# A change to a kernel

A Trainium2 kernel in Tile for eight cores. Each change is traced through the code before it is run; then its result is given, and at the end why.

## The inputs

From the reference program:

~~~python
D_MODEL = 1024
BATCH = 1
SEQ = 256
DEPTH = 2
D_MIX = D_MODEL
CONV_DIM = D_MIX // 4
CONV_K = 3
MLA_HEADS = 8
MLA_NOPE = 64
MLA_ROPE = 32
MLA_V = 64
MLA_Q_RANK = 384
MLA_KV_RANK = 256
LRU_DIM = D_MIX // 4
LRU_BLOCKS = 4
LRU_BW = LRU_DIM // LRU_BLOCKS
LRU_CONV_K = 4
LRU_C = 8.0
ROPE_THETA = 10000.0
Q_BLOCK = 128
D_FF = 3584
N_EXPERTS = 8
TOP_K = 2
N_DENSE = (DEPTH + 1) // 2
N_MOE = DEPTH // 2
DN_ALPHA = (2.0 * DEPTH) ** 0.25
DN_BETA = (8.0 * DEPTH) ** -0.25
LN_EPS = 1e-5
RMS_EPS = 1e-6
IN_SPLITS = (CONV_DIM, CONV_DIM, CONV_DIM, MLA_Q_RANK, MLA_KV_RANK, MLA_ROPE, LRU_DIM, LRU_DIM)
D_IN = sum(IN_SPLITS)
MIX_SPLITS = (CONV_DIM, MLA_HEADS * MLA_V, LRU_DIM)
kernel_name = "hymba_style_conv_mla_rglru_moe_encoder"
~~~

The reference program's inputs, by name, type and shape, before any split over the cores:

~~~text
x: bfloat16 [1, 256, 1024]
ln_in_g: bfloat16 [1024]
ln_in_b: bfloat16 [1024]
w_in: bfloat16 [2, 1024, 1952]
conv_w: bfloat16 [2, 3, 256]
q_norm_g: bfloat16 [2, 384]
w_uq: bfloat16 [2, 384, 768]
kv_norm_g: bfloat16 [2, 256]
w_ukv: bfloat16 [2, 256, 1024]
lru_conv_w: bfloat16 [2, 4, 256]
lru_conv_b: bfloat16 [2, 256]
lru_wa: bfloat16 [2, 2, 4, 64, 64]
lru_ba: bfloat16 [2, 2, 256]
lru_wi: bfloat16 [2, 2, 4, 64, 64]
lru_bi: bfloat16 [2, 2, 256]
lru_lam: bfloat16 [2, 2, 256]
mix_norm_g: bfloat16 [2, 1024]
w_out: bfloat16 [2, 1024, 1024]
ln1_g: bfloat16 [2, 1024]
ln1_b: bfloat16 [2, 1024]
dense_w_gate: bfloat16 [1, 1024, 3584]
dense_w_up: bfloat16 [1, 1024, 3584]
dense_w_down: bfloat16 [1, 3584, 1024]
moe_w_router: bfloat16 [1, 1024, 8]
moe_w_gate: bfloat16 [1, 8, 1024, 3584]
moe_w_up: bfloat16 [1, 8, 1024, 3584]
moe_w_down: bfloat16 [1, 8, 3584, 1024]
ln2_g: bfloat16 [2, 1024]
ln2_b: bfloat16 [2, 1024]
~~~

## The kernel

This version passes the check below.

~~~python
import ml_dtypes
import numpy as np
from concourse import bass, mybir
F32 = mybir.dt.float32
F16 = mybir.dt.float16
BF16 = mybir.dt.bfloat16
I32 = mybir.dt.int32
ALU = mybir.AluOpType
AF = mybir.ActivationFunctionType
AX = mybir.AxisListType
GROUPS = [list(range(8))]
ALL8 = ("core_a", "core_b", "hbm")
ALPHA = float((2.0 * 2) ** 0.25)
SCALE = float(96 ** -0.5)
def input_shard_spec():
    return {
        "x": (None, ALL8, None),
        "conv_w": (None, None, ALL8),
        "w_uq": (None, None, ALL8),
        "w_ukv": (None, None, ALL8),
        "lru_wa": (None, None, ("core_a", "core_b"), None, "hbm"),
        "lru_wi": (None, None, ("core_a", "core_b"), None, "hbm"),
        "lru_ba": (None, None, ALL8),
        "lru_bi": (None, None, ALL8),
        "lru_lam": (None, None, ALL8),
        "dense_w_gate": (None, None, ALL8),
        "dense_w_up": (None, None, ALL8),
        "dense_w_down": (None, ALL8, None),
        "moe_w_gate": (None, ALL8, None, None),
        "moe_w_up": (None, ALL8, None, None),
        "moe_w_down": (None, ALL8, None, None),
    }
def _consts():
    c = np.zeros((128, 1280), np.float32)
    c[:, 0:128] = 1.0 / 1024
    c[:, 128:256] = 1.0
    g = c[:, 256:384]
    g[0:64, 0:64] = 1.0 / 512
    g[64:96, 64:96] = 1.0 / 256
    g[96:128, 96:128] = 1.0 / 256
    c[:, 384:512] = np.arange(128, dtype=np.float32)[None, :]
    c[:, 512:640] = (np.arange(128)[:, None] < np.arange(128)[None, :]).astype(np.float32)
    pos = np.arange(256, dtype=np.float32)
    inv = np.float32(10000.0) ** (-np.arange(0, 32, 2, dtype=np.float32) / np.float32(32))
    ang = (pos[:, None] * inv[None, :]).astype(np.float32)
    cos, sin = np.cos(ang).T, np.sin(ang).T
    cc, ss = np.concatenate([cos, cos], 0), np.concatenate([-sin, sin], 0)
    c[0:32, 640:896], c[32:64, 640:896] = cc, ss
    c[64:96, 640:896] = cc * np.float32(SCALE)
    c[64:96, 896:1152] = ss * np.float32(SCALE)
    c[:, 1152:1280] = (np.arange(128)[:, None] // 4 == np.arange(128)[None, :] // 4) / 1024.0
    h = np.eye(128).astype(np.float16)
    return c, h, np.eye(128).astype(ml_dtypes.bfloat16)
def kernel(tc, ins, outs):
    nc = tc.nc
    V, S, G, T, Q = nc.vector, nc.scalar, nc.gpsimd, nc.tensor, nc.sync
    out = outs[0]
    cnp, hnp, bnp = _consts()
    cdr = nc.inline_tensor(cnp, "k_const_f32")
    hdr = nc.inline_tensor(hnp, "k_const_f16")
    bdr = nc.inline_tensor(bnp, "k_const_bf16")
    pid = Q.partition_id()
    own32 = pid * 32
    oth32 = (pid // 2) * 64 + (32 - (pid % 2) * 32)
    def sync_dep(a, b):
        tc.add_manual_dep(
            a.ins, b.ins.name,
            mybir.DependencyInfo(mybir.DependencyClass.Sync, mybir.DependencyReason.DATA),
            reason="pacing",
        )
    from contextlib import ExitStack
    with ExitStack() as es:
        wp = es.enter_context(tc.sbuf_pool(name="wp", bufs=1))
        cp = es.enter_context(tc.sbuf_pool(name="cp", bufs=1))
        bk = es.enter_context(tc.sbuf_pool(name="bk", bufs=1))
        pp = es.enter_context(tc.psum_pool(name="pp", bufs=8))
        def ps(dt=F32, n=512):
            return pp.tile([128, n], dt, name="psb", tag="psb")
        mxs = ExitStack()
        wk = mxs.enter_context(tc.sbuf_pool(name="mx", bufs=1))
        def r128(ap):
            return ap.rearrange("(k c) -> k c", c=128)
        xin = cp.tile([32, 1024], BF16, name="xin")
        Q.dma_start(out=xin[:], in_=ins["x"][0])
        identb = cp.tile([128, 128], BF16, name="identb")
        Q.dma_start(out=identb[:], in_=bdr[:, :])
        cones = cp.tile([128, 128], F32, name="cones")
        S.dma_start(out=cones[:], in_=cdr[:, 0:128])
        pr0 = cp.tile([16, 128], BF16, name="pr0")
        S.dma_start(out=pr0[0:8, :], in_=r128(ins["ln_in_g"][:]))
        S.dma_start(out=pr0[8:16, :], in_=r128(ins["ln_in_b"][:]))
        identh = cp.tile([128, 128], F16, name="identh")
        cf = cp.tile([128, 512], F32, name="cf")
        rope = wk.tile([128, 512], F32, name="rope")
        ropeo = wk.tile([64, 32], F32, name="ropeo")
        pr = cp.tile([128, 128], BF16, name="pr")
        pr2 = cp.tile([48, 128], BF16, name="pr2")
        epsb = cp.tile([128, 3], F32, name="epsb")
        for i, v in enumerate((1e-5, 1e-6, 1e-18)):
            V.memset(epsb[:, i:i + 1], v)
        V.memset(pr[:], 0.0)
        V.memset(pr2[:], 0.0)
        state = {"gate": None}
        def gate(inst):
            state["gate"] = inst
        def ld(out_ap, in_ap, q=None):
            d = (q or Q).dma_start(out=out_ap, in_=in_ap)
            if state["gate"] is not None:
                sync_dep(d, state["gate"])
            return d
        W = [dict() for _ in range(2)]
        def load_lat(l):
            win = ins["w_in"][l].rearrange("(k p) c -> p k c", p=128)
            W[l]["lat"] = []
            for i in range(2):
                t = wp.tile([128, 4, 704], BF16, name="lat%d_%d" % (l, i), tag="D%d" % (3 + i))
                ld(t[:, :, 0:672], win[:, 4 * i:4 * i + 4, 768:1440], Q)
                G.tensor_copy(t[:, :, 672:688], t[:, :, 656:672])
                G.tensor_copy(t[:, :, 688:704], t[:, :, 640:656])
                W[l]["lat"].append(t)
        def load_mixer(l, mid=None):
            w = W[l]
            win = ins["w_in"][l].rearrange("(k p) c -> p k c", p=128)
            z = w["z"] = wk.tile([128, 8, 224], BF16, name="z%d" % l)
            for j, o in ((4, own32 + 1696), (6, oth32 + 1696), (0, own32), (1, own32 + 256), (2, own32 + 512), (3, own32 + 1440)):
                if j == 2 and mid:
                    mid()
                ld(z[:, :, 32 * j:32 * j + 32], win[:, :, bass.ds(o, 32)])
            uq_ = w["uq"] = wk.tile([128, 3, 128], BF16, name="uq%d" % l)
            ld(uq_[:, :, 0:96], ins["w_uq"][l].rearrange("(k p) c -> p k c", p=128))
            w["ukv"] = wk.tile([128, 2, 128], BF16, name="ukv%d" % l)
            ld(w["ukv"][:], ins["w_ukv"][l].rearrange("(k p) c -> p k c", p=128))
            hb = (pid % 2) * 32
            for nm in ("lru_wa", "lru_wi"):
                t = wk.tile([96, 2, 32], BF16, name=nm + str(l))
                w[nm] = t
                G.memset(t[:], 0.0)
                src = ins[nm][l, :, 0].rearrange("d r c -> r d c")
                ld(t[0:32], src[bass.ds(hb, 32)])
                ld(t[64:96], src[bass.ds(32 - hb, 32)])
            G.tensor_copy(z[:, :, 160:192], z[:, :, 128:160])
            G.tensor_copy(uq_[:, :, 96:112], uq_[:, :, 80:96])
            G.tensor_copy(uq_[:, :, 112:128], uq_[:, :, 64:80])
        def load_wout(l, halves=(0, 1), mid=None):
            wo = ins["w_out"][l]
            W[l].setdefault("out", [])
            for i in halves:
                t = wp.tile([128, 4, 1024], BF16, name="wout%d_%d" % (l, i), tag="D%d" % (5 + i))
                W[l]["out"].append(t)
                if i == 0 and mid:
                    mid(t)
                    continue
                ld(t[0:64], wo[256 + 256 * i:512 + 256 * i].rearrange("(r p) d -> p r d", p=64))
                ld(t[64:96], wo[128 * i:128 * i + 128].rearrange("(r p) d -> p r d", p=32))
                ld(t[96:128], wo[768 + 128 * i:896 + 128 * i].rearrange("(r p) d -> p r d", p=32))
        load_lat(0)
        for j, o in ((0, own32), (2, oth32)):
            lcw_ = ins["lru_conv_w"][:, :, :].rearrange("l k c -> (l k) c")
            Q.dma_start(out=pr2[0:8, 32 * j:32 * j + 32], in_=lcw_[:, bass.ds(o, 32)])
            Q.dma_start(out=pr2[8:10, 32 * j:32 * j + 32], in_=ins["lru_conv_b"][:, bass.ds(o, 32)])
        Q.dma_start(out=ropeo[:], in_=cdr[0:64, bass.ds(own32 + 640, 32)])
        for j, nm in enumerate(("lru_ba", "lru_bi", "lru_lam")):
            G.dma_start(out=pr2[10 + 2 * j:12 + 2 * j, 0:64], in_=ins[nm][:, :, :].rearrange("l d c -> l (d c)"))
        G.dma_start(out=pr2[16:22, 64:96], in_=ins["conv_w"][:, :, :].rearrange("l k c -> (l k) c"))
        G.dma_start(out=pr2[32:38, :], in_=ins["q_norm_g"][:, :].rearrange("l (k c) -> (l k) c", c=128))
        G.dma_start(out=pr2[38:42, :], in_=ins["kv_norm_g"][:, :].rearrange("l (k c) -> (l k) c", c=128))
        def late_params():
            for i, nm in enumerate(("ln1_g", "ln1_b", "ln2_g", "ln2_b")):
                ld(pr[16 + 16 * i:32 + 16 * i, :], ins[nm][:, :].rearrange("l (k c) -> (l k) c", c=128))
            for l in range(2):
                mg = ins["mix_norm_g"][l]
                rows = pr[90 + 8 * l:98 + 8 * l, :]
                ld(rows[:, 0:64], mg[256:768].rearrange("(r c) -> r c", c=64))
                ld(rows[:, 64:96], mg[0:256].rearrange("(r c) -> r c", c=32))
                ld(rows[:, 96:128], mg[768:1024].rearrange("(r c) -> r c", c=32))
        def transpose_params():
            pt_ps = ps(BF16, 1024)
            T.transpose(pt_ps[0:128, 0:128], pr[:], identb[:])
            V.tensor_copy(pt[:], pt_ps[:, 0:128])
        wr = cp.tile([128, 8, 8], BF16, name="wr")
        qmask = cp.tile([128, 128], F32, name="qmask")
        gq = cp.tile([128, 256], BF16, name="gq")
        bq = cp.tile([128, 256], BF16, name="bq")
        gsrc = ins["moe_w_gate"][0, 0].rearrange("(k p) c -> p k c", p=128)
        usrc = ins["moe_w_up"][0, 0].rearrange("(k p) c -> p k c", p=128)
        dsrc = ins["moe_w_down"][0, 0].rearrange("(j p) c -> p j c", p=128)
        dg = wp.tile([128, 8, 448], BF16, name="dg", tag="D0")
        du = wp.tile([128, 8, 448], BF16, name="du", tag="D1")
        dd = wp.tile([112, 4, 1024], BF16, name="dd", tag="D2")
        mg_t, mu_t = {}, {}
        def load_ff(which, j, pool=None):
            ts, src, nm = ((mg_t, gsrc, "mg"), (mu_t, usrc, "mu"))[which]
            t = (pool or wp).tile([128, 8, 512], BF16, name="%s%d" % (nm, j))
            ts[j] = t
            for hf in range(2):
                ld(t[:, 4 * hf:4 * hf + 4, :], src[:, 4 * hf:4 * hf + 4, 512 * j:512 * j + 512])
        pt = cp.tile([128, 128], F32, name="pt")
        pt2 = cp.tile([128, 48], F32, name="pt2")
        pin = cp.tile([128, 16], F32, name="pin")
        x0 = wk.tile([128, 8, 32], F32, name="x0", tag="uu")
        def load_x0():
            xp_ = ps(BF16, 1024)
            for k in range(8):
                T.transpose(xp_[:, 32 * k:32 * k + 32], xin[:, 128 * k:128 * k + 128], identb[0:32, 0:32])
            V.tensor_copy(x0[:].rearrange("p k t -> p (k t)"), xp_[:, 0:256])
        def load_pin(after):
            pp_ = ps(BF16, 1024)
            T.transpose(pp_[:, 0:16], pr0[:], identb[0:16, 0:16])
            order(S.copy(pin[:], pp_[:, 0:16]), after)
        def params(mm, dve):
            order(V.tensor_copy(pr2[0:10, 32:64], pr2[0:10, 0:32]), dve)
            pt_ps = ps(BF16, 1024)
            order(T.transpose(pt_ps[0:128, 0:48], pr2[:], identb[0:48, 0:48]), mm)
            V.tensor_copy(pt2[:], pt_ps[:, 0:48])
        LN_EPS, RMS_EPS, TINY = (epsb[:, i:i + 1] for i in range(3))
        table = {"ins": None}
        def order(a, b):
            tc.add_manual_dep(
                a.ins, b.ins.name,
                mybir.DependencyInfo(mybir.DependencyClass.NoSync, mybir.DependencyReason.DATA),
                reason="activation table order",
            )
        def use_table(name, after=()):
            p = S.preload_act_table_set(name)
            for a in after:
                order(p, a)
            if table["ins"] is not None:
                order(p, table["ins"])
            table["ins"] = p
        def act(*a, **k):
            i = S.activation(*a, **k)
            if table["ins"] is not None:
                order(i, table["ins"])
            return i
        def power(dst, src, eps, p, scale=1.0):
            act(dst, src, AF.Ln, bias=eps, scale=scale)
            return act(dst, dst, AF.Exp, scale=p)
        LNT, TANHT = "natural_log_exp_and_others", "exp_and_others"
        use_table(LNT)
        ones_d = cones[:]
        ones1, gmask, iota, tri = (cf[:, 128 * i:128 * i + 128] for i in range(4))
        cosT, sinT = rope[64:96, 0:256], rope[64:96, 256:512]
        coso, sino = ropeo[0:32, :], ropeo[32:64, :]
        sp = cp.tile([64, 8], F32, name="sp")
        def decay_rates():
            lam = pt2[0:64, 14:16]
            nl, e, w1, d1, ln, mk = (cp.tile([64, 2], F32, name="sp%d" % i) for i in range(6))
            S.activation(nl[:], lam, AF.Abs)
            act(e[:], nl[:], AF.Exp, scale=-1.0)
            V.tensor_scalar(out=w1[:], in0=e[:], scalar1=1.0, scalar2=None, op0=ALU.add)
            V.tensor_scalar(out=d1[:], in0=w1[:], scalar1=1.0, scalar2=None, op0=ALU.subtract)
            V.tensor_scalar(out=mk[:], in0=d1[:], scalar1=0.0, scalar2=None, op0=ALU.is_equal)
            last = act(ln[:], w1[:], AF.Ln)
            V.tensor_add(ln[:], ln[:], mk[:])
            V.tensor_add(d1[:], d1[:], mk[:])
            V.reciprocal(d1[:], d1[:])
            V.tensor_mul(ln[:], ln[:], d1[:])
            V.tensor_mul(ln[:], ln[:], e[:])
            V.tensor_scalar(out=nl[:], in0=lam, scalar1=-1.0, scalar2=0.0, op0=ALU.mult, op1=ALU.max)
            V.tensor_add(ln[:], ln[:], nl[:])
            V.tensor_scalar(out=sp[:, 0:2], in0=ln[:], scalar1=2.0, scalar2=None, op0=ALU.mult)
            V.tensor_scalar(out=sp[:, 6:8], in0=ln[:], scalar1=-4.0, scalar2=None, op0=ALU.mult)
            V.tensor_scalar(out=sp[:, 2:6], in0=pt2[0:64, 10:14], scalar1=0.5, scalar2=None, op0=ALU.mult)
            return last
        xall = cp.tile([128, 8, 256], F16, name="xall", tag="ex0")
        lall = wk.tile([128, 8, 384], F16, name="lall")
        yall = wk.tile([128, 8, 32], F32, name="yall")
        def xchg(dst, src, stream, **kw):
            with tc.collective(replica_groups=GROUPS, shared_outs=[dst[:]], sems=1, stream=stream) as cc:
                inc = cc.remote_dma_broadcast_einops(dst[:], src[:], remote_sem=cc.sems[0], **kw)
                cc.wait_inc(cc.sems[0], inc, acquire=[dst[:]])
        def bc(ap, shape, axis):
            return ap.unsqueeze(axis).to_broadcast(shape)
        def layer_norm(r, g, b, nm, then=None, planes=None, mid=None):
            st = bk.tile([128, 2, 32], F32, name="ln_st")
            sq = bk.tile([128, 8, 32], F32, name="ln_sq")
            sqi = S.activation(sq[:], r[:], AF.Square)
            if mid:
                mid(sqi)
            V.tensor_reduce(out=st[:, 0, :], in_=r[:].rearrange("p k t -> p t k"), axis=AX.X, op=ALU.add)
            V.tensor_reduce(out=st[:, 1, :], in_=sq[:].rearrange("p k t -> p t k"), axis=AX.X, op=ALU.add)
            p_ = ps()
            T.matmul(p_[:, 0:64], ones_d, st[:].rearrange("p a t -> p (a t)"), start=True, stop=True)
            m2 = bk.tile([128, 2, 32], F32, name="ln_m2")
            S.activation(m2[:, 0], p_[:, 0:32], AF.Square)
            V.tensor_tensor(m2[:, 1], p_[:, 32:64], m2[:, 0], ALU.subtract)
            rs = bk.tile([128, 32], F32, name="ln_rs")
            last = power(rs[:], m2[:, 1], LN_EPS, -0.5)
            if then:
                use_table(then, [last])
            c = bk.tile([128, 8, 32], F32, name="ln_c")
            sh = [128, 8, 32]
            V.tensor_tensor(c[:], r[:], bc(p_[:, 0:32], sh, 1), ALU.subtract)
            V.tensor_tensor(c[:], c[:], bc(g, sh, 2), ALU.mult)
            V.tensor_tensor(c[:], c[:], bc(rs[:], sh, 1), ALU.mult)
            xh = bk.tile([128, 8, 32], F16, name="xh", bufs=2)
            state["ln"] = V.tensor_tensor(xh[:], c[:], bc(b, sh, 2), ALU.add)
            if planes is None:
                xo = bk.tile([128, 8, 32], F32, name="x_" + nm, tag="xres", bufs=2)
                G.tensor_tensor(xo[:], c[:], bc(b, sh, 2), ALU.add)
                return xo, xh
            xo = bk.tile([128, 8, 32], F32, name="x_" + nm, tag="xres", bufs=2)
            V.tensor_tensor(xo[:], c[:], bc(b, sh, 2), ALU.add)
            return xo, xh
        def mixer(l, x, xh, after_x, after_l, after_y, pre=None):
            w = W[l]
            xchg(xall, xh[:].rearrange("p k t -> p (k t)"), "x", repeat="R p f -> S p R f")
            xl = wk.tile([128, 8, 32], F16, name="xl")
            gate(state["ln"])
            after_x()
            xli = V.tensor_sub(xl[:], x[:], xh[:])
            lp = ps()
            for b in range(6):
                m = 128 if b < 5 else 64
                n = 0
                for pl in (xh, xl):
                    for k in range(8):
                        li = T.matmul(lp[0:m, 32 * b:32 * b + 32], w["lat"][k // 4][:, k % 4, 128 * b:128 * b + m], pl[:, k, :], start=(n == 0), stop=(n == 15))
                        n += 1
            if l == 0:
                params(li, xli)
            st = wk.tile([128, 2, 32], F32, name="lat_st")
            sq = wk.tile([128, 5, 32], F32, name="lat_sq", tag="uu")
            lpv = lp[:, 0:192].rearrange("p (b t) -> p b t", b=6)
            S.activation(sq[:, 0:3], lpv[:, 0:3], AF.Square, scale=float((1024 / 384) ** 0.5))
            S.activation(sq[:, 3:5], lpv[:, 3:5], AF.Square, scale=2.0)
            V.tensor_reduce(out=st[:, 0, :], in_=sq[:, 0:3].rearrange("p k t -> p t k"), axis=AX.X, op=ALU.add)
            V.tensor_reduce(out=st[:, 1, :], in_=sq[:, 3:5].rearrange("p k t -> p t k"), axis=AX.X, op=ALU.add)
            p_ = ps()
            T.matmul(p_[:, 0:64], ones_d, st[:].rearrange("p a t -> p (a t)"), start=True, stop=True)
            rs = wk.tile([128, 2, 32], F32, name="lat_rs")
            last = [power(rs[:].rearrange("p a t -> p (a t)"), p_[:, 0:64], RMS_EPS, -0.5)]
            if pre:
                last.append(pre())
            use_table(TANHT, last)
            ln_ = wk.tile([128, 6, 32], F32, name="lat_n", tag="rt")
            sh = [128, 3, 32]
            V.tensor_tensor(ln_[:, 0:3], lpv[:, 0:3], bc(pt2[:, 32 + 3 * l:35 + 3 * l], sh, 2), ALU.mult)
            sh2 = [128, 2, 32]
            V.tensor_tensor(ln_[:, 3:5], lpv[:, 3:5], bc(pt2[:, 38 + 2 * l:40 + 2 * l], sh2, 2), ALU.mult)
            V.memset(ln_[:, 5, :], 0.0)
            kr = wk.tile([32, 2, 32], F32, name="kr")
            V.tensor_tensor(kr[:, 0], lp[0:32, 160:192], coso, ALU.mult)
            V.tensor_tensor(kr[:, 1], lp[32:64, 160:192], sino, ALU.mult)
            V.tensor_add(ln_[0:32, 5], kr[:, 0], kr[:, 1])
            V.tensor_tensor(ln_[:, 0:3], ln_[:, 0:3], bc(rs[:, 0], sh, 1), ALU.mult)
            V.tensor_tensor(ln_[:, 3:5], ln_[:, 3:5], bc(rs[:, 1], sh2, 1), ALU.mult)
            lw = wk.tile([128, 2, 6, 32], F16, name="lw")
            V.tensor_copy(lw[:, 0], ln_[:])
            lwi = V.tensor_sub(lw[:, 1], ln_[:], lw[:, 0])
            xchg(lall, lw[:].rearrange("p a b t -> p (a b t)"), "l", repeat="R p f -> S p R f")
            gate(lwi)
            after_l()
            lv = lall[:].rearrange("p r (a b t) -> p r a b t", a=2, b=6)
            zA, zB = ps(), ps()
            for k in range(8):
                T.matmul(zB[0:96, 0:256], w["z"][:, k, 128:224], xall[:, :, 32 * k:32 * k + 32], start=(k == 0), stop=(k == 7))
            for k in range(8):
                T.matmul(zA[:, 0:256], w["z"][:, k, 0:128], xall[:, :, 32 * k:32 * k + 32], start=(k == 0), stop=(k == 7))
            Y = wk.tile([128, 256], F32, name="Y")
            t1, t2, t3, t4, t5, t6 = (wk.tile([128, 260], F32, name="mt%d" % i) for i in range(6))
            xp = wk.tile([96, 260], F32, name="xp")
            V.memset(xp[:, 0:1], 0.0)
            V.memset(xp[:, 257:260], 0.0)
            S.copy(xp[:, 1:257], zB[0:96, 0:256])
            xc = wk.tile([96, 256], F32, name="xc")
            xc16 = wk.tile([96, 256], F16, name="xc16")
            V.tensor_scalar(out=xc[:], in0=xp[:, 0:256], scalar1=pt2[0:96, 4 * l:4 * l + 1], scalar2=pt2[0:96, 8 + l:9 + l], op0=ALU.mult, op1=ALU.add)
            for k in range(1, 4):
                V.scalar_tensor_tensor(out=xc[:], in0=xp[:, k:k + 256], scalar=pt2[0:96, 4 * l + k:4 * l + k + 1], in1=xc[:], op0=ALU.mult, op1=ALU.add)
            S.copy(xc16[:], xc[:])
            gp = ps()
            T.matmul(gp[0:64, 0:256], w["lru_wa"][:].rearrange("p d c -> p (d c)"), xc16[:], start=True, stop=True)
            T.matmul(gp[0:64, 256:512], w["lru_wi"][:].rearrange("p d c -> p (d c)"), xc16[:], start=True, stop=True)
            ta, ti, sv, aa, sq2 = (t[0:64, 0:256] for t in (t1, t2, t3, t5, t6))
            uu = wk.tile([64, 256], F32, name="uu", tag="uu")
            th = [act(ta, gp[0:64, 0:256], AF.Tanh, scale=0.5, bias=sp[:, 2 + l:3 + l])]
            th += [act(sv, ta, AF.Tanh, scale=sp[:, l:l + 1], bias=sp[:, l:l + 1])]
            th += [act(ti, gp[0:64, 256:512], AF.Tanh, scale=0.5, bias=sp[:, 4 + l:5 + l])]
            th += [act(aa, ta, AF.Exp, scale=sp[:, 6 + l:7 + l], bias=sp[:, 6 + l:7 + l])]
            gl, gs, gt = t1[:, 0:256], t2[:, 0:256], t3[:, 0:256]
            r_ = slice(96, 128)
            S.copy(gl[r_, :], zA[r_, 0:256])
            S.activation(gs[r_, :], zA[r_, 0:256], AF.Square)
            V.tensor_scalar(out=gs[r_, :], in0=gs[r_, :], scalar1=0.044715, scalar2=1.0, op0=ALU.mult, op1=ALU.add)
            V.tensor_tensor(gs[r_, :], gs[r_, :], gl[r_, :], ALU.mult)
            th += [act(gt[r_, :], gs[r_, :], AF.Tanh, scale=0.7978845608028654)]
            V.scalar_tensor_tensor(out=uu[:], in0=ti, scalar=1.0, in1=xc[0:64, :], op0=ALU.add, op1=ALU.mult)
            V.scalar_tensor_tensor(out=uu[:], in0=aa, scalar=1.0, in1=uu[:], op0=ALU.add, op1=ALU.mult)
            A, B, cb, tc_ = t1, t2[:, 0:256], t3[:, 0:256], t4[:, 0:256]
            V.memset(A[64:96, 0:1], 0.0)
            V.memset(A[64:96, 257:260], 0.0)
            S.copy(B[64:96, :], zA[32:64, 0:256])
            V.tensor_tensor(A[64:96, 1:257], zA[64:96, 0:256], B[64:96, :], ALU.mult)
            S.copy(cb[64:96, :], zA[0:32, 0:256])
            cw = pt2[64:96, 16 + 3 * l:19 + 3 * l]
            V.tensor_scalar(out=tc_[64:96, :], in0=A[64:96, 0:256], scalar1=cw[:, 0:1], scalar2=None, op0=ALU.mult)
            for k in range(1, 3):
                V.scalar_tensor_tensor(out=tc_[64:96, :], in0=A[64:96, k:k + 256], scalar=cw[:, k:k + 1], in1=tc_[64:96, :], op0=ALU.mult, op1=ALU.add)
            G.tensor_tensor(Y[64:96, :], tc_[64:96, :], cb[64:96, :], ALU.mult)
            kps, qps, sws, vps = ps(), ps(), ps(), ps()
            n = 0
            for pl in range(2):
                for k in range(2):
                    T.matmul(kps[0:64, 0:256], w["ukv"][:, k, 0:64], lv[:, :, pl, 3 + k, :], start=(n == 0), stop=(n == 3))
                    n += 1
            for pl in range(2):
                T.matmul(kps[64:96, 0:256], identh[0:32, 0:32], lv[0:32, :, pl, 5, :], start=(pl == 0), stop=(pl == 1))
            n = 0
            for pl in range(2):
                for k in range(3):
                    T.matmul(qps[0:96, 0:256], w["uq"][:, k, 0:96], lv[:, :, pl, k, :], start=(n == 0), stop=(n == 5))
                    n += 1
            n = 0
            for pl in range(2):
                for k in range(3):
                    T.matmul(sws[64:96, 0:256], w["uq"][:, k, 96:128], lv[:, :, pl, k, :], start=(n == 0), stop=(n == 5))
                    n += 1
            kvc = wk.tile([128, 2, 8, 32], F16, name="kvc")
            for k in range(2):
                G.tensor_copy(kvc[:, k], lv[:, :, 0, 3 + k, :])
            for tb in range(2):
                for k in range(2):
                    T.matmul(vps[:, 64 * tb:64 * tb + 64], kvc[:, k, 4 * tb:4 * tb + 4, :].rearrange("p r t -> p (r t)"), w["ukv"][:, k, 64:128], start=(k == 0), stop=(k == 1))
            Kt = wk.tile([96, 256], F32, name="Kt", tag="Kt")
            Qt = wk.tile([96, 256], F32, name="Qt")
            rt = wk.tile([96, 256], F32, name="rt", tag="rt")
            S.copy(Kt[:], kps[0:96, 0:256])
            S.mul(Qt[0:64], qps[0:64, 0:256], SCALE)
            V.tensor_tensor(Qt[64:96], qps[64:96, 0:256], cosT, ALU.mult)
            V.tensor_tensor(rt[64:96], sws[64:96, 0:256], sinT, ALU.mult)
            qadd = V.tensor_add(Qt[64:96], Qt[64:96], rt[64:96])
            vs = wk.tile([128, 2, 64], F16, name="vs")
            S.copy(vs[:].rearrange("p a d -> p (a d)"), vps[:, 0:128])
            use_table(LNT, th)
            power(sq2, sv, TINY[0:64], 0.5)
            mx = wk.tile([128, 2], F32, name="mx")
            sm = wk.tile([128, 2], F32, name="sm")
            dgm = wk.tile([128, 2, 128], F16, name="dgm")
            P = [wk.tile([128, 256], F16, name="P%d" % b) for b in range(2)]
            for b in range(2):
                sc = ps()
                T.matmul(sc[:, 0:256], Qt[:, 128 * b:128 * b + 128], Kt[:], start=True, stop=True)
                V.tensor_reduce(out=mx[:, b:b + 1], in_=sc[:, 0:256], axis=AX.X, op=ALU.max, negate=True)
                act(P[b][:], sc[:, 0:256], AF.Exp, bias=mx[:, b:b + 1], accum_out=sm[:, b:b + 1])
                V.reciprocal(sm[:, b:b + 1], sm[:, b:b + 1])
                V.tensor_scalar(out=dgm[:, b], in0=identh[:], scalar1=sm[:, b:b + 1], scalar2=None, op0=ALU.mult)
            PT = [wk.tile([128, 256], F16, name="PT%d" % b) for b in range(2)]
            yp = ps()
            for kb in range(2):
                ptp = ps()
                for b in range(2):
                    T.matmul(ptp[:, 128 * b:128 * b + 128], P[b][:, 128 * kb:128 * kb + 128], dgm[:, b], start=True, stop=True)
                if kb:
                    S.copy(PT[kb][:], ptp[:, 0:256])
                else:
                    V.tensor_copy(PT[kb][:], ptp[:, 0:256])
            for kb in range(2):
                T.matmul(yp[0:64, 0:256], vs[:, kb], PT[kb][:], start=(kb == 0), stop=(kb == 1))
            yi = V.tensor_copy(Y[0:64, :], yp[0:64, 0:256])
            order(V.tensor_mul(uu[:], uu[:], sq2), qadd)
            h0, h1 = t5[96:128, 0:256], t6[96:128, 0:256]
            V.tensor_tensor_scan(h0, aa[0:32, :], uu[0:32, :], 0.0, ALU.mult, ALU.add)
            V.tensor_tensor_scan(h1[:, ::-1], aa[32:64, ::-1], uu[32:64, ::-1], 0.0, ALU.mult, ALU.add)
            V.scalar_tensor_tensor(out=gl[r_, :], in0=gt[r_, :], scalar=1.0, in1=gl[r_, :], op0=ALU.add, op1=ALU.mult)
            V.tensor_add(h0, h0, h1)
            V.scalar_tensor_tensor(out=Y[96:128, :], in0=h0, scalar=0.25, in1=gl[96:128, :], op0=ALU.mult, op1=ALU.mult)
            if l == 0:
                transpose_params()
            xchg(yall, Y, "y", rearrange="R p (S t) -> S p R t")
            ysq = wk.tile([128, 8, 32], F32, name="ysq", tag="rt")
            yg = wk.tile([128, 8, 32], F32, name="yg", tag="Kt")
            V.tensor_mul(ysq[:], yall[:], yall[:])
            gate(yi)
            after_y()
            G.tensor_tensor(yg[:], yall[:], bc(pt[:, 90 + 8 * l:98 + 8 * l], [128, 8, 32], 2), ALU.mult)
            ys = wk.tile([128, 32], F32, name="ys")
            V.tensor_reduce(out=ys[:], in_=ysq[:].rearrange("p k t -> p t k"), axis=AX.X, op=ALU.add)
            p_ = ps()
            T.matmul(p_[:, 0:32], gmask, ys[:], start=True, stop=True)
            yv = wk.tile([128, 32], F32, name="yv")
            power(yv[:], p_[:, 0:32], RMS_EPS, -0.5)
            yn = wk.tile([128, 8, 32], F16, name="yn")
            V.tensor_tensor(yn[:], yg[:], bc(yv[:], [128, 8, 32], 1), ALU.mult)
            op = ps()
            for b in range(8):
                for r in range(8):
                    T.matmul(op[:, 32 * b:32 * b + 32], w["out"][r // 4][:, r % 4, 128 * b:128 * b + 128], yn[:, r, :], start=(r == 0), stop=(r == 7))
            res = bk.tile([128, 8, 32], F32, name="res")
            V.scalar_tensor_tensor(out=res[:].rearrange("p k t -> p (k t)"), in0=x[:].rearrange("p k t -> p (k t)"), scalar=ALPHA, in1=op[:, 0:256], op0=ALU.mult, op1=ALU.add)
            return layer_norm(res, pt[:, 16 + 8 * l:24 + 8 * l], pt[:, 32 + 8 * l:40 + 8 * l], "a%d" % l, then=TANHT, planes=l or None)
        def reduce_scatter(pt16, x):
            fall = cp.tile([128, 8, 256], F16, name="fall", tag="ex1")
            with tc.collective(replica_groups=GROUPS, shared_outs=[fall[:]], sems=1, stream="f") as cc:
                inc = cc.remote_dma_broadcast_einops(
                    fall[:].rearrange("p r (b t) -> p r b t", b=8), pt16[:], remote_sem=cc.sems[0], rearrange="R p b (S t) -> S p R b t")
                cc.wait_inc(cc.sems[0], inc, acquire=[fall[:]])
            p_ = ps()
            for r in range(8):
                T.matmul(p_[:, 0:256], identh[:], fall[:, r, :], start=(r == 0), stop=(r == 7))
            res = bk.tile([128, 8, 32], F32, name="res")
            V.scalar_tensor_tensor(out=res[:].rearrange("p k t -> p (k t)"), in0=x[:].rearrange("p k t -> p (k t)"), scalar=ALPHA, in1=p_[:, 0:256], op0=ALU.mult, op1=ALU.add)
            return res
        def silu_mul(dst, g, u, tmp):
            i = act(tmp, g, AF.Tanh, scale=0.5)
            V.scalar_tensor_tensor(out=tmp, in0=tmp, scalar=1.0, in1=g, op0=ALU.add, op1=ALU.mult)
            V.scalar_tensor_tensor(out=dst, in0=tmp, scalar=0.5, in1=u, op0=ALU.mult, op1=ALU.mult)
            return i
        md = {}
        def load_down(i):
            md[i] = wp.tile([128, 4, 1024], BF16, name="md%d" % i, tag="D%d" % i)
            ld(md[i][:], dsrc[:, 4 * i:4 * i + 4, :])
        load_x0()
        x, xh = layer_norm(x0, pin[:, 0:8], pin[:, 8:16], "in", planes=1, mid=load_pin)
        half = []
        wo0 = ins["w_out"][0]
        load_mixer(0, lambda: gate(state["ln"]))
        def load_pieces(*ps_):
            for which, j, hf in ps_:
                ts, src, nm = ((mg_t, gsrc, "mg"), (mu_t, usrc, "mu"))[which]
                if j not in ts:
                    ts[j] = wp.tile([128, 8, 512], BF16, name="%s%d" % (nm, j))
                ld(ts[j][:, 4 * hf:4 * hf + 4, :], src[:, 4 * hf:4 * hf + 4, 512 * j:512 * j + 512])
        def seg0x():
            ld(identh[:], hdr[:, :])
            ld(rope[64:96, :], cdr[64:96, 640:1152])
            load_wout(0, (0,), half.append)
            ld(half[0][0:64], wo0[256:512].rearrange("(r p) d -> p r d", p=64))
        def seg0l():
            late_params()
            ld(cf[:, 0:256], cdr[:, 128:384])
            ld(half[0][64:96], wo0[0:128].rearrange("(r p) d -> p r d", p=32))
            ld(half[0][96:128], wo0[768:896].rearrange("(r p) d -> p r d", p=32))
            load_wout(0, (1,))
            ld(dg[:], ins["dense_w_gate"][0].rearrange("(k p) c -> p k c", p=128))
        def seg0y():
            ld(du[:], ins["dense_w_up"][0].rearrange("(k p) c -> p k c", p=128))
            ld(dd[:], ins["dense_w_down"][0].rearrange("(k p) c -> p k c", p=112))
            load_lat(1)
        def segE():
            load_mixer(1)
            load_wout(1)
            ld(cf[:, 256:512], cdr[:, 384:640])
            ld(wr[:], ins["moe_w_router"][0].rearrange("(k p) e -> p k e", p=128))
            ld(qmask[:], cdr[:, 1152:1280])
            for t, nm in ((gq, "ln2_g"), (bq, "ln2_b")):
                ld(t[:], ins[nm][1].rearrange("(q c) -> q c", q=4).unsqueeze(0).to_broadcast([32, 4, 256]))
            load_pieces((0, 0, 0))
        def segF():
            load_pieces((0, 0, 1), (1, 0, 0), (1, 0, 1), (0, 1, 0))
        def seg1x():
            load_pieces((0, 1, 1), (1, 1, 0))
        def seg1l():
            load_pieces((1, 1, 1), (0, 2, 0), (0, 2, 1), (1, 2, 0), (1, 2, 1), (0, 3, 0))
        def seg1y():
            load_pieces((0, 3, 1), (1, 3, 0), (1, 3, 1), (0, 4, 0), (0, 4, 1))
        x, xh = mixer(0, x, xh, seg0x, seg0l, seg0y, decay_rates)
        xchg(xall, xh[:].rearrange("p k t -> p (k t)"), "x", repeat="R p f -> S p R f")
        gate(state["ln"])
        segE()
        hT = bk.tile([112, 4, 256], F16, name="hT", tag="xt")
        for c in range(4):
            gu = ps()
            for o, wt in ((0, dg), (256, du)):
                for k in range(8):
                    T.matmul(gu[0:112, o:o + 256], wt[:, k, 112 * c:112 * c + 112], xall[:, :, 32 * k:32 * k + 32], start=(k == 0), stop=(k == 7))
            tmp = bk.tile([128, 256], F32, name="ftmp", tag="ftmp", bufs=2)
            last = silu_mul(hT[:, c], gu[0:112, 0:256], gu[0:112, 256:512], tmp[0:112])
        use_table(LNT, [last])
        part = bk.tile([128, 8, 256], F16, name="part")
        for b2 in range(4):
            dp = ps()
            for i in range(2):
                b = 2 * b2 + i
                for c in range(4):
                    T.matmul(dp[:, 256 * i:256 * i + 256], dd[:, c, 128 * b:128 * b + 128], hT[:, c], start=(c == 0), stop=(c == 3))
            fi = (V.tensor_copy if b2 % 2 else S.copy)(part[:, 2 * b2:2 * b2 + 2].rearrange("p a t -> p (a t)"), dp[:])
        gate(fi)
        segF()
        x, xh = layer_norm(reduce_scatter(part, x), pt[:, 48:56], pt[:, 64:72], "b0", planes=1)
        x, xh = mixer(1, x, xh, seg1x, seg1l, seg1y)
        mxs.close()
        wk = lk = es.enter_context(tc.sbuf_pool(name="lk", bufs=1, reuse_waits="tile"))
        wrf = cp.tile([128, 8, 8], F32, name="wrf")
        G.tensor_copy(wrf[:], wr[:])
        rp = ps()
        for k in range(8):
            T.matmul(rp[0:32, 0:8], x[:, k, :], wrf[:, k, :], start=(k == 0), stop=(k == 7))
        tp = ps(F16, 1024)
        for k in range(8):
            T.transpose(tp[0:32, 128 * k:128 * k + 128], xh[:, k, :], identh[:])
        xt = bk.tile([32, 1024], F16, name="xt", tag="xt")
        S.copy(xt[:, 0:512], tp[0:32, 0:512])
        V.tensor_copy(xt[:, 512:1024], tp[0:32, 512:1024])
        xg = cp.tile([128, 2, 1024], F16, name="xg", tag="ex0")
        xchg(xg, xt, "x", repeat="R (a h) c -> S (R a) h c", sizes=dict(h=2))
        m8 = wk.tile([32, 8], F32, name="m8")
        V.max(m8[:], rp[0:32, 0:8])
        nm1 = wk.tile([32, 2], F32, name="nm1")
        V.tensor_scalar(out=nm1[:, 0:1], in0=m8[:, 0:1], scalar1=-1.0, scalar2=None, op0=ALU.mult)
        ee = wk.tile([32, 16], F32, name="ee")
        act(ee[:, 0:8], rp[0:32, 0:8], AF.Exp, bias=nm1[:, 0:1])
        gates = wk.tile([32, 8], F32, name="gates")
        V.scalar_tensor_tensor(out=ee[:, 8:16], in0=rp[0:32, 0:8], scalar=m8[:, 1:2], in1=ee[:, 0:8], op0=ALU.is_ge, op1=ALU.mult, accum_out=nm1[:, 1:2])
        V.reciprocal(nm1[:, 1:2], nm1[:, 1:2])
        gi = V.tensor_scalar(out=gates[:], in0=ee[:, 8:16], scalar1=nm1[:, 1:2], scalar2=None, op0=ALU.mult)
        C = cp.tile([128, 2], F32, name="C")
        xchg(C, gates, "g", rearrange="R (a h) S -> S (R a) h", sizes=dict(h=2))
        gate(gi)
        xq = cp.tile([128, 256], F16, name="xq")
        ld(xq[:], xt[:].rearrange("t (q c) -> t q c", q=4))
        load_ff(1, 4)
        for j in (5, 6):
            load_ff(0, j, lk)
            load_ff(1, j, lk)
        for i in range(7):
            load_down(i)
        M = wk.tile([128, 2], F32, name="M")
        V.tensor_scalar(out=M[:], in0=C[:], scalar1=0.0, scalar2=None, op0=ALU.is_gt)
        sp_ = ps()
        T.matmul(sp_[:, 0:2], tri, M[:], start=True, stop=True)
        T.matmul(sp_[:, 2:4], ones1, M[:], start=True, stop=True)
        slot = wk.tile([128, 8], F32, name="slot")
        V.tensor_copy(slot[:, 4:8], sp_[:, 0:4])
        V.tensor_add(slot[:, 0:1], slot[:, 4:5], slot[:, 5:6])
        V.tensor_add(slot[:, 1:2], slot[:, 0:1], M[:, 0:1])
        cnt = wk.tile([128, 1], I32, name="cnt")
        V.tensor_add(cnt[:], slot[:, 6:7], slot[:, 7:8])
        V.tensor_scalar(out=slot[:, 2:4], in0=slot[:, 0:2], scalar1=128.0, scalar2=None, op0=ALU.subtract)
        pout = bk.tile([128, 2, 1024], F16, name="pout", tag="part")
        def route(so):
            s01 = wk.tile([128, 2, 128], F16, name="s01")
            sg = wk.tile([128, 2, 128], F16, name="sg")
            for h in range(2):
                V.tensor_scalar(out=s01[:, h], in0=iota, scalar1=slot[:, so + h:so + h + 1], scalar2=M[:, h:h + 1], op0=ALU.is_equal, op1=ALU.mult)
            for h in range(2):
                V.tensor_scalar(out=sg[:, h], in0=iota, scalar1=slot[:, so + h:so + h + 1], scalar2=C[:, h:h + 1], op0=ALU.is_equal, op1=ALU.mult)
            xe = wk.tile([128, 8, 128], F16, name="xe")
            for q in range(2):
                gp = ps()
                for i in range(4):
                    b = 4 * q + i
                    for h in range(2):
                        T.matmul(gp[:, 128 * i:128 * i + 128], xg[:, h, 128 * b:128 * b + 128], s01[:, h], start=(h == 0), stop=(h == 1))
                (V.tensor_copy if q else S.copy)(xe[:, 4 * q:4 * q + 4].rearrange("p a s -> p (a s)"), gp[:])
            gtp = ps(F16, 1024)
            for h in range(2):
                T.transpose(gtp[:, 128 * h:128 * h + 128], sg[:, h], identh[:])
            GT = wk.tile([128, 2, 128], F16, name="GT")
            V.tensor_copy(GT[:].rearrange("p h t -> p (h t)"), gtp[:, 0:256])
            return xe, GT
        xe, GT = route(0)
        fe = bk.tile([128, 1024], F16, name="fe", tag="xt")
        def scatter(o, d, GT, n, first):
            S.copy(fe[0:n, o:o + 256], d[0:n, 0:256])
            V.tensor_copy(fe[0:n, o + 256:o + 512], d[0:n, 256:512])
            for h in range(2):
                dp = ps()
                T.matmul(dp[:], GT[0:n, h], fe[0:n, o:o + 512], start=True, stop=True)
                dst = pout[:, h, o:o + 512]
                if first:
                    (V.tensor_copy if h else S.copy)(dst, dp[:])
                else:
                    V.tensor_add(dst, dst, dp[:])
        hts = (cp.tile([128, 16, 128], F16, name="hta", tag="ex1"), wk.tile([128, 12, 128], F16, name="htb"))
        def experts(n):
            for j2 in range(14):
                gu = ps()
                for o, wt in ((0, mg_t), (256, mu_t)):
                    for i in range(2):
                        j = 2 * j2 + i
                        for k in range(8):
                            T.matmul(gu[:, o + n * i:o + n * i + n], wt[j // 4][:, k, 128 * (j % 4):128 * (j % 4) + 128], xe[:, k, 0:n], start=(k == 0), stop=(k == 7))
                tmp = bk.tile([128, 256], F32, name="ftmp", tag="ftmp", bufs=2)
                silu_mul(hts[j2 // 8][:, 2 * (j2 % 8):2 * (j2 % 8) + 2, 0:n],
                         gu[:, 0:2 * n].rearrange("p (a s) -> p a s", a=2), gu[:, 256:256 + 2 * n].rearrange("p (a s) -> p a s", a=2),
                         tmp[:, 0:2 * n].rearrange("p (a s) -> p a s", a=2))
            for o in (0, 512):
                d = ps()
                for j in range(28):
                    T.matmul(d[0:n, :], hts[j // 16][:, j % 16, 0:n], md[j // 4][:, j % 4, o:o + 512], start=(j == 0), stop=(j == 27))
                scatter(o, d, GT, n, True)
        def overflow():
            xe, GT = route(2)
            d0, d1 = ps(), ps()
            hs = bk.tile([128, 512], F16, name="hs", tag="ln_sq")
            hT2 = bk.tile([128, 4, 128], F16, name="hT2", tag="ln_c")
            for j in range(7):
                g_, u_ = ps(), ps()
                for t_, wt in ((g_, mg_t), (u_, mu_t)):
                    for k in range(8):
                        T.matmul(t_[:], xe[:, k], wt[j][:, k, :], start=(k == 0), stop=(k == 7))
                for hf in range(2):
                    tmp = bk.tile([128, 256], F32, name="ftmp", tag="ftmp", bufs=2)
                    silu_mul(hs[:, 256 * hf:256 * hf + 256], g_[:, 256 * hf:256 * hf + 256], u_[:, 256 * hf:256 * hf + 256], tmp[:])
                htp = ps(F16, 1024)
                for i in range(4):
                    T.transpose(htp[:, 128 * i:128 * i + 128], hs[:, 128 * i:128 * i + 128], identh[:])
                V.tensor_copy(hT2[:].rearrange("p a s -> p (a s)"), htp[:, 0:512])
                for o, d in ((0, d0), (512, d1)):
                    for i in range(4):
                        T.matmul(d[:], hT2[:, i], md[j][:, i, o:o + 512], start=(j == 0 and i == 0), stop=(j == 6 and i == 3))
            scatter(0, d0, GT, 128, False)
            scatter(512, d1, GT, 128, False)
        n_routed = nc.values_load(cnt[0:1, 0:1], min_val=0, max_val=256)
        table["ins"] = None
        with tc.If(n_routed <= 96) as c96:
            experts(96)
        with c96.Else():
            experts(128)
        table["ins"] = None
        with tc.If(n_routed > 128):
            overflow()
        table["ins"] = None
        fall = cp.tile([128, 8, 256], F16, name="fall2", tag="ex1")
        xchg(fall, pout, "f", rearrange="R (S a) h (q c) -> S (a h q) R c", sizes=dict(q=4))
        use_table(LNT)
        p_ = ps()
        for r in range(8):
            T.matmul(p_[:, 0:256], identh[:], fall[:, r, :], start=(r == 0), stop=(r == 7))
        rq = bk.tile([128, 256], F32, name="res")
        st2 = wk.tile([128, 8], F32, name="st2")
        V.scalar_tensor_tensor(out=rq[:], in0=xq[:], scalar=ALPHA, in1=p_[:, 0:256], op0=ALU.mult, op1=ALU.add, accum_out=st2[:, 0:1])
        sqq = bk.tile([128, 256], F32, name="ln_sq")
        act(sqq[:], rq[:], AF.Square, accum_out=st2[:, 1:2])
        mp = ps()
        T.matmul(mp[:, 0:2], qmask[:], st2[:, 0:2], start=True, stop=True)
        V.tensor_copy(st2[:, 2:4], mp[:, 0:2])
        V.tensor_mul(st2[:, 4:5], st2[:, 2:3], st2[:, 2:3])
        V.tensor_sub(st2[:, 4:5], st2[:, 3:4], st2[:, 4:5])
        power(st2[:, 5:6], st2[:, 4:5], LN_EPS, -0.5)
        yq = bk.tile([128, 256], F32, name="ln_c")
        V.tensor_scalar(out=yq[:], in0=rq[:], scalar1=st2[:, 2:3], scalar2=st2[:, 5:6], op0=ALU.subtract, op1=ALU.mult)
        V.tensor_tensor(yq[:], yq[:], gq[:], ALU.mult)
        ob = bk.tile([128, 256], BF16, name="ob", tag="xt")
        V.tensor_tensor(ob[:], yq[:], bq[:], ALU.add)
        of = bk.tile([128, 8, 256], BF16, name="of", tag="part")
        xchg(of, ob, "o", repeat="R p c -> S p R c")
        Q.dma_start(out=out[0].rearrange("(r t) (q c) -> (t q) r c", r=8, q=4), in_=of[:])
~~~

## The check

Each version is built for the chip and then run in the instruction-level simulator with its race detector on. The run must end, and the outputs must be finite and agree with the reference within bounds. A version can fail by a data race, a semaphore race, a deadlock, NaN or inf, wrong values, a read of memory that it has not written, or a refusal by the build. The simulator fills memory that was never written with NaN and refuses most reads of bytes that still belong to an earlier tile. Tile gives a tile its slot at its first write; tiles of one tag take their slots in the order in which the code first writes them, while other ready work may be reordered; a deadlock over slots is found when the kernel is built.

## Change 1, to the kernel above

~~~diff
--- before.py
+++ after.py
@@ -526,12 +526,12 @@
             ld(rope[64:96, :], cdr[64:96, 640:1152])
             load_wout(0, (0,), half.append)
             ld(half[0][0:64], wo0[256:512].rearrange("(r p) d -> p r d", p=64))
+            ld(half[0][64:96], wo0[0:128].rearrange("(r p) d -> p r d", p=32))
         def seg0l():
-            late_params()
             ld(cf[:, 0:256], cdr[:, 128:384])
-            ld(half[0][64:96], wo0[0:128].rearrange("(r p) d -> p r d", p=32))
             ld(half[0][96:128], wo0[768:896].rearrange("(r p) d -> p r d", p=32))
             load_wout(0, (1,))
+            late_params()
             ld(dg[:], ins["dense_w_gate"][0].rearrange("(k p) c -> p k c", p=128))
         def seg0y():
             ld(du[:], ins["dense_w_up"][0].rearrange("(k p) c -> p k c", p=128))
@@ -545,15 +545,15 @@
             ld(qmask[:], cdr[:, 1152:1280])
             for t, nm in ((gq, "ln2_g"), (bq, "ln2_b")):
                 ld(t[:], ins[nm][1].rearrange("(q c) -> q c", q=4).unsqueeze(0).to_broadcast([32, 4, 256]))
-            load_pieces((0, 0, 0))
         def segF():
-            load_pieces((0, 0, 1), (1, 0, 0), (1, 0, 1), (0, 1, 0))
+            load_pieces((0, 0, 0), (0, 0, 1), (1, 0, 0), (1, 0, 1))
         def seg1x():
-            load_pieces((0, 1, 1), (1, 1, 0))
+            load_pieces((0, 1, 0), (0, 1, 1), (1, 1, 0))
         def seg1l():
-            load_pieces((1, 1, 1), (0, 2, 0), (0, 2, 1), (1, 2, 0), (1, 2, 1), (0, 3, 0))
+            load_pieces((1, 1, 1), (0, 2, 0), (0, 2, 1), (1, 2, 0), (1, 2, 1), (0, 3, 0), (0, 3, 1))
         def seg1y():
-            load_pieces((0, 3, 1), (1, 3, 0), (1, 3, 1), (0, 4, 0), (0, 4, 1))
+            load_pieces((1, 3, 0), (1, 3, 1), (0, 4, 0), (0, 4, 1), (1, 4, 0), (1, 4, 1))
+            load_down(0)
         x, xh = mixer(0, x, xh, seg0x, seg0l, seg0y, decay_rates)
         xchg(xall, xh[:].rearrange("p k t -> p (k t)"), "x", repeat="R p f -> S p R f")
         gate(state["ln"])
@@ -586,12 +586,12 @@
         rp = ps()
         for k in range(8):
             T.matmul(rp[0:32, 0:8], x[:, k, :], wrf[:, k, :], start=(k == 0), stop=(k == 7))
-        tp = ps(F16, 1024)
+        tp = [ps(F16, 1024) for _ in range(2)]
         for k in range(8):
-            T.transpose(tp[0:32, 128 * k:128 * k + 128], xh[:, k, :], identh[:])
+            T.transpose(tp[k // 4][0:32, 128 * (k % 4):128 * (k % 4) + 128], xh[:, k, :], identh[:])
         xt = bk.tile([32, 1024], F16, name="xt", tag="xt")
-        S.copy(xt[:, 0:512], tp[0:32, 0:512])
-        V.tensor_copy(xt[:, 512:1024], tp[0:32, 512:1024])
+        S.copy(xt[:, 0:512], tp[0][0:32, 0:512])
+        V.tensor_copy(xt[:, 512:1024], tp[1][0:32, 0:512])
         xg = cp.tile([128, 2, 1024], F16, name="xg", tag="ex0")
         xchg(xg, xt, "x", repeat="R (a h) c -> S (R a) h c", sizes=dict(h=2))
         m8 = wk.tile([32, 8], F32, name="m8")
@@ -609,11 +609,10 @@
         gate(gi)
         xq = cp.tile([128, 256], F16, name="xq")
         ld(xq[:], xt[:].rearrange("t (q c) -> t q c", q=4))
-        load_ff(1, 4)
         for j in (5, 6):
             load_ff(0, j, lk)
             load_ff(1, j, lk)
-        for i in range(7):
+        for i in range(1, 7):
             load_down(i)
         M = wk.tile([128, 2], F32, name="M")
         V.tensor_scalar(out=M[:], in0=C[:], scalar1=0.0, scalar2=None, op0=ALU.is_gt)
@@ -628,14 +627,15 @@
         V.tensor_add(cnt[:], slot[:, 6:7], slot[:, 7:8])
         V.tensor_scalar(out=slot[:, 2:4], in0=slot[:, 0:2], scalar1=128.0, scalar2=None, op0=ALU.subtract)
         pout = bk.tile([128, 2, 1024], F16, name="pout", tag="part")
+        s01 = wk.tile([128, 2, 128], F16, name="s01")
+        sg = wk.tile([128, 2, 128], F16, name="sg")
+        xe = wk.tile([128, 8, 128], F16, name="xe")
+        GT = wk.tile([128, 2, 128], F16, name="GT")
         def route(so):
-            s01 = wk.tile([128, 2, 128], F16, name="s01")
-            sg = wk.tile([128, 2, 128], F16, name="sg")
             for h in range(2):
                 V.tensor_scalar(out=s01[:, h], in0=iota, scalar1=slot[:, so + h:so + h + 1], scalar2=M[:, h:h + 1], op0=ALU.is_equal, op1=ALU.mult)
             for h in range(2):
                 V.tensor_scalar(out=sg[:, h], in0=iota, scalar1=slot[:, so + h:so + h + 1], scalar2=C[:, h:h + 1], op0=ALU.is_equal, op1=ALU.mult)
-            xe = wk.tile([128, 8, 128], F16, name="xe")
             for q in range(2):
                 gp = ps()
                 for i in range(4):
@@ -646,22 +646,20 @@
             gtp = ps(F16, 1024)
             for h in range(2):
                 T.transpose(gtp[:, 128 * h:128 * h + 128], sg[:, h], identh[:])
-            GT = wk.tile([128, 2, 128], F16, name="GT")
             V.tensor_copy(GT[:].rearrange("p h t -> p (h t)"), gtp[:, 0:256])
-            return xe, GT
-        xe, GT = route(0)
+        route(0)
         fe = bk.tile([128, 1024], F16, name="fe", tag="xt")
         def scatter(o, d, GT, n, first):
-            S.copy(fe[0:n, o:o + 256], d[0:n, 0:256])
-            V.tensor_copy(fe[0:n, o + 256:o + 512], d[0:n, 256:512])
+            w = d.shape[1]
+            (V.tensor_copy if (o // 256) % 2 else S.copy)(fe[0:n, o:o + w], d[0:n, :])
             for h in range(2):
                 dp = ps()
-                T.matmul(dp[:], GT[0:n, h], fe[0:n, o:o + 512], start=True, stop=True)
-                dst = pout[:, h, o:o + 512]
+                T.matmul(dp[:, 0:w], GT[0:n, h], fe[0:n, o:o + w], start=True, stop=True)
+                dst = pout[:, h, o:o + w]
                 if first:
-                    (V.tensor_copy if h else S.copy)(dst, dp[:])
+                    (V.tensor_copy if h else S.copy)(dst, dp[:, 0:w])
                 else:
-                    V.tensor_add(dst, dst, dp[:])
+                    V.tensor_add(dst, dst, dp[:, 0:w])
         hts = (cp.tile([128, 16, 128], F16, name="hta", tag="ex1"), wk.tile([128, 12, 128], F16, name="htb"))
         def experts(n):
             for j2 in range(14):
@@ -675,13 +673,13 @@
                 silu_mul(hts[j2 // 8][:, 2 * (j2 % 8):2 * (j2 % 8) + 2, 0:n],
                          gu[:, 0:2 * n].rearrange("p (a s) -> p a s", a=2), gu[:, 256:256 + 2 * n].rearrange("p (a s) -> p a s", a=2),
                          tmp[:, 0:2 * n].rearrange("p (a s) -> p a s", a=2))
-            for o in (0, 512):
+            for o, w in ((0, 512), (512, 256), (768, 256)):
                 d = ps()
                 for j in range(28):
-                    T.matmul(d[0:n, :], hts[j // 16][:, j % 16, 0:n], md[j // 4][:, j % 4, o:o + 512], start=(j == 0), stop=(j == 27))
-                scatter(o, d, GT, n, True)
+                    T.matmul(d[0:n, 0:w], hts[j // 16][:, j % 16, 0:n], md[j // 4][:, j % 4, o:o + w], start=(j == 0), stop=(j == 27))
+                scatter(o, d[:, 0:w], GT, n, True)
         def overflow():
-            xe, GT = route(2)
+            route(2)
             d0, d1 = ps(), ps()
             hs = bk.tile([128, 512], F16, name="hs", tag="ln_sq")
             hT2 = bk.tile([128, 4, 128], F16, name="hT2", tag="ln_c")
@@ -700,26 +698,27 @@
                 for o, d in ((0, d0), (512, d1)):
                     for i in range(4):
                         T.matmul(d[:], hT2[:, i], md[j][:, i, o:o + 512], start=(j == 0 and i == 0), stop=(j == 6 and i == 3))
-            scatter(0, d0, GT, 128, False)
-            scatter(512, d1, GT, 128, False)
+            scatter(0, d0[:], GT, 128, False)
+            scatter(512, d1[:], GT, 128, False)
         n_routed = nc.values_load(cnt[0:1, 0:1], min_val=0, max_val=256)
         table["ins"] = None
         with tc.If(n_routed <= 96) as c96:
             experts(96)
         with c96.Else():
+            table["ins"] = None
             experts(128)
-        table["ins"] = None
-        with tc.If(n_routed > 128):
-            overflow()
+            with tc.If(n_routed > 128):
+                table["ins"] = None
+                overflow()
         table["ins"] = None
         fall = cp.tile([128, 8, 256], F16, name="fall2", tag="ex1")
         xchg(fall, pout, "f", rearrange="R (S a) h (q c) -> S (a h q) R c", sizes=dict(q=4))
-        use_table(LNT)
+        st2 = wk.tile([128, 8], F32, name="st2")
+        use_table(LNT, [S.copy(st2[:, 6:7], pout[:, 0, 0:1])])
         p_ = ps()
         for r in range(8):
             T.matmul(p_[:, 0:256], identh[:], fall[:, r, :], start=(r == 0), stop=(r == 7))
         rq = bk.tile([128, 256], F32, name="res")
-        st2 = wk.tile([128, 8], F32, name="st2")
         V.scalar_tensor_tensor(out=rq[:], in0=xq[:], scalar=ALPHA, in1=p_[:, 0:256], op0=ALU.mult, op1=ALU.add, accum_out=st2[:, 0:1])
         sqq = bk.tile([128, 256], F32, name="ln_sq")
         act(sqq[:], rq[:], AF.Square, accum_out=st2[:, 1:2])
~~~

### Trace

1. Hunks in order.
 - seg0x/seg0l: `half[0][64:96]` load moves to seg0x; `late_params()` moves behind `load_wout(0, (1,))`.
 - segE/segF/seg1x/seg1l/seg1y: pieces of mg/mu shift; mu4 and `load_down(0)` (tag D0) enter seg1y.
 - Router transposes: one F16 PSUM tile becomes two.
 - Tail loads: `load_ff(1, 4)` goes; `load_down` covers 1..6.
 - route: s01, sg, xe, GT become single tiles in lk.
 - scatter: width comes from `d.shape[1]`; experts use widths 512, 256, 256.
 - overflow's If is nested in Else; `table["ins"]` resets move.
 - st2 is created earlier; an `S.copy` from pout precedes `use_table(LNT)`.

2. Does w_out half 0 still have all its rows? seg0x writes [0:64] and [64:96] of `half[0]`; seg0l writes [96:128]. The tile is appended by `load_wout(0, (0,), half.append)` before either `half[0]` use. Its readers, the `w["out"][r // 4]` matmuls, are traced after `after_y()`. All 128 partitions are written.

3. Does pr arrive before its transpose? `transpose_params()` is traced in mixer 0 after `after_l()`, so the `late_params` loads precede `T.transpose(pt_ps[0:128, 0:128], pr[:], ...)` in the code and Tile carries the read-after-write. The `V.memset(pr[:], 0.0)` still comes first. `cf[:, 0:256]` (gmask) also stays in seg0l, ahead of the gmask matmul. Only queue position changes.

4. Counting the pieces.
 - segF: mg0 h0, mg0 h1, mu0 h0, mu0 h1.
 - seg1x: mg1 h0, mg1 h1, mu1 h0.
 - seg1l: mu1 h1, mg2 both, mu2 both, mg3 both.
 - seg1y: mu3 both, mg4 both, mu4 both.
 - Tail: mg5, mu5, mg6, mu6 in lk.
 
 All 14 tiles get both halves. `load_pieces` names mu4 `"%s%d"` in wp with shape [128, 8, 512], exactly what `load_ff(1, 4)` made by default, so the space is the same. The first matmul reading them is in `experts`, traced later.

5. Can md0 in D0 stall? D0 holds dg (8*448*2 = 7168 bytes) and then md0 (8192 bytes); the slot is sized to the larger, as before. md0's first write is now in seg1y of mixer 1. The readers of dg are the `hT` loop's matmuls, traced before `segF`, and nothing they need comes after the md0 load on Q. They feed part, then the "f" exchange, whose result mixer 1 needs anyway. The DMA is gated on `yi` of mixer 1, later than all of these. No cycle appears. `range(1, 7)` plus index 0 gives md0..md6, so `md[j // 4]` for j up to 27 reaches 6.

6. Router transposes. Each tile is 1024*2 = 2048 bytes, one bank. For k=0 the write is `tp[0]` columns 0:128, for k=3 columns 384:512, for k=4 `tp[1]` columns 0:128, for k=7 columns 384:512. The copies read 0:512 of each, so every read column is written on partitions 0..31. Live banks are rp, tp0 and tp1, against 8 slots. The Trainium skill's PSUM page warns that a transpose of 2-byte elements writes pairs in one word and clears the bank's bits; runs of 128 at even offsets are whole aligned words, and nothing accumulates there. ScalarE and VectorE now read different banks, which cannot collide.

7. Single xe/GT/s01/sg. Inside `route` these names are only subscripted, never rebound, so closures find the outer tiles. route(0) writes all of them: s01 and sg for h=0,1, xe for q=0 (blocks 0..3) and q=1 (4..7), GT from 256 columns. In `overflow`, `route(2)` overwrites xe after the expert matmuls read it, and GT after the first scatter read it. These are write-after-read pairs on tracked tiles. The later `scatter(0, d0[:], GT, 128, False)` is meant to use the new GT, and does.

8. scatter by hand, n=96. o=0: w=512, `(0 // 256) % 2` = 0, ScalarE writes fe[0:96, 0:512]. o=512: w=256, 2 % 2 = 0, ScalarE writes 512:768. o=768: 3 % 2 = 1, VectorE writes 768:1024. The d matmul uses `md[...][:, ..., o:o + w]`, widths matching `d[0:n, 0:w]`. Each `dp[:, 0:w]` is written and then copied to `pout[:, h, o:o + w]`; over three trips both h rows of pout cover 0:1024. PSUM reads are fp32 on ScalarE and VectorE, which is legal. In overflow, `d0[:]` gives w=512 for o=0 and 512, covering 1024. fe rows 96..127 stay unwritten when n=96, and `GT[0:n, h]`, `fe[0:n, ...]` do not read them. `.shape` on a sliced access pattern is ordinary.

9. Does nesting change the branch meaning? Counts 97..128 take Else only; above 128 take Else, then overflow; up to 96 take neither. The old outer test `> 128` gave the same sets. pout is written by `experts(128)` before overflow's `V.tensor_add`. Overflow holds d0 and d1 plus g_, u_ and htp: 5 of 8 slots, then dp. How the builder balances waits when the inner branch is skipped is not in the printed lines; Tile handles an If as one unit and generates all semaphores, and nothing printed contradicts a nested If.

10. Activation tables. `act` never sets `table["ins"]`; only `use_table` does, and none runs inside the branches. The added resets are therefore no-ops, while they avoid edges across blocks. The set active on entry is TANHT from mixer 1's last layer norm, which serves the branch's Tanh; the ScalarE copies are fillers, as the skill's ScalarE page puts copy in every set.

11. The added `S.copy(st2[:, 6:7], pout[:, 0, 0:1])`. pout is SBUF, written on every path. ScalarE may read F16 and write F32. Column 6 is read by nobody, and columns 0 to 5 have their own writers. It makes the LNT load follow the branches. pout's slot, tag "part", next goes to `of`, which peers write. Could a peer overwrite pout under this copy? The release of pout depends on all accessors, this copy included, and the collective on `of` acquires the slot after that. The copy is also early, ahead of the final norm. st2 has a slot in lk either way.

12. Weighing: no counted piece, column or row is missing, and no slot order creates a cycle. The riskiest new access is the overflow block inside Else rewriting xe and GT that `experts(128)` read; it closes on tracked dependencies on the same tiles, with the residual doubt in how nested Ifs are built. The forecast is a pass.

Verdict before the run: it passes the check (chance of passing: 86 in 100).

### Result

The version passed the check.

## Why change 1 passed

A near version deadlocked:

~~~text
concourse.bass_interp.DeadlockException: Deadlock detected!
Tile xe_2674 (needed by I-2667, BassTileConditionalBlock from kernel.py::711) is waiting for a slot of tag 'xe' (without tag= or offset=, a tile's tag is its name) of pool 'lk' (bufs=1); all of that tag's slots are held by xe_1371.
If the tiles on a line above must be live at the same time, raise bufs= for their tag or give some of them another tag.
Core 0 deadlocked waiting for tile slot xe_2674 (space=SB, bytes=262144, tag=Some("xe_lk_1279")) in instruction I-2667
~~~

From that version to this one:

~~~diff
--- before.py
+++ after.py
@@ -628,12 +628,13 @@
         V.tensor_scalar(out=slot[:, 2:4], in0=slot[:, 0:2], scalar1=128.0, scalar2=None, op0=ALU.subtract)
         pout = bk.tile([128, 2, 1024], F16, name="pout", tag="part")
+        s01 = wk.tile([128, 2, 128], F16, name="s01")
+        sg = wk.tile([128, 2, 128], F16, name="sg")
+        xe = wk.tile([128, 8, 128], F16, name="xe")
+        GT = wk.tile([128, 2, 128], F16, name="GT")
         def route(so):
-            s01 = wk.tile([128, 2, 128], F16, name="s01")
-            sg = wk.tile([128, 2, 128], F16, name="sg")
             for h in range(2):
                 V.tensor_scalar(out=s01[:, h], in0=iota, scalar1=slot[:, so + h:so + h + 1], scalar2=M[:, h:h + 1], op0=ALU.is_equal, op1=ALU.mult)
             for h in range(2):
                 V.tensor_scalar(out=sg[:, h], in0=iota, scalar1=slot[:, so + h:so + h + 1], scalar2=C[:, h:h + 1], op0=ALU.is_equal, op1=ALU.mult)
-            xe = wk.tile([128, 8, 128], F16, name="xe")
             for q in range(2):
                 gp = ps()
@@ -646,8 +647,6 @@
             for h in range(2):
                 T.transpose(gtp[:, 128 * h:128 * h + 128], sg[:, h], identh[:])
-            GT = wk.tile([128, 2, 128], F16, name="GT")
             V.tensor_copy(GT[:].rearrange("p h t -> p (h t)"), gtp[:, 0:256])
-            return xe, GT
-        xe, GT = route(0)
+        route(0)
         fe = bk.tile([128, 1024], F16, name="fe", tag="xt")
         def scatter(o, d, GT, n, first):
@@ -681,5 +680,5 @@
                 scatter(o, d[:, 0:w], GT, n, True)
         def overflow():
-            xe, GT = route(2)
+            route(2)
             d0, d1 = ps(), ps()
             hs = bk.tile([128, 512], F16, name="hs", tag="ln_sq")
~~~

The place most likely to break is overflow, now nested inside `with c96.Else():` next to `experts(128)`. It rebuilds xe and GT, which the expert code in the same Else reads (`xe[:, k, 0:n]`, `GT[0:n, h]`).

In the near version `xe, GT = route(2)` made a second xe. Its tag xe in pool lk has bufs=1. The message says xe_2674, needed by the conditional block I-2667, waits for the slot held by xe_1371. The rule is a Tile language rule: a tile's release depends on all its accessors, and an If is scheduled as one unit. By the diff headers, line 711 of the near version is `with tc.If(n_routed > 128):`, so I-2667 is the inner block. xe_1371 is read by `experts(128)` in the Else around it, so it cannot be released until the outer If has run, while the inner block, a part of that If, cannot start without a slot for xe_2674.

Here `xe = wk.tile([128, 8, 128], F16, name="xe")` and the GT line stand once, before `def route(so):`, and `route(2)` writes the same tiles. No second slot is asked for; the rewrite is a tracked write after read inside the block. GT had the same shape of fault, but the message names only xe. s01 and sg are read only in route, outside the block the first time, so their old tiles could be released.

In the kernel before the change overflow stood in a separate If after the first, so the first block could finish and free xe before the second.

On a chip. No chip run of this version is shown, and a pass in the simulator leaves that open.

The trace in hindsight. The forecast was right. Step 7 decided it: it saw that route rebinds nothing and that the rewrite of xe and GT is a write after read on the same tiles. It did not ask why one tile is needed, or count slots of the tag xe under the nested If; step 12's "no slot order creates a cycle" had behind it D0 in step 5, the PSUM slots in steps 6 and 9 and the tag "part" in step 11, but nothing on xe or GT.

One incomplete wording: step 7, "GT after the first scatter read it"; `experts(128)` calls scatter three times, at 0, 512 and 768, and each reads GT before overflow rewrites it. The piece counts (20 halves, 10 tiles), the 7168 and 8192 bytes and the 5 of 8 PSUM slots recount correctly.

Step 9 rested on unseen builder behaviour for nested Ifs; the pass settles that the nesting builds. Step 10 contradicts itself: it rightly calls the added resets no-ops, since `table["ins"]` is already None before the first If, so they avoid no edges across blocks.

To carry over. When a conditional block is moved inside another arm, check each bufs=1 tag whose new tile is made in the inner block while the old tile, first written before the outer block, is still read in that outer block: the outer unit can then never free the slot it needs.
